# Two-layer network: FFN, recurrent and retention mixing, cross attention, final norm

A Trainium2 kernel in Tile, and a series of changes to it. Each change is traced through the code, then its result is given.

The kernel runs two layers of four phases over 256 tokens held as two blocks of 128: a feed-forward network, a mixing phase with a recurrent and a retention branch, cross attention and a second feed-forward network. Python generators emit the instructions; `Em` interleaves them by an estimated clock, and the tensor engine keeps that emitted order. `Slots` hands out 49 SBUF and 8 PSUM tiles by index, each index being a tag with one buffer, while weights stream through `load_w` and are split into high and low F32R parts for `mm3`. In `norm` a matmul with ones sums squares per token and a `pow` on GpSimd gives the scale. In `rw_chain` the function `solve()` inverts triangular blocks in 31 GpSimd steps and writes them to the DRAM tile `xg`, which `inv()` loads into `W` after `ev_xg`; semaphores follow from the tracked tile accesses.

## The inputs

The reference program's inputs, by name, type and shape:

~~~text
x: float32 [1, 256, 1024]
mem: float32 [1, 256, 1024]
positions: int32 [1, 256]
norm_g: float32 [2, 4, 1024]
ffn_w_in: float32 [2, 2, 1024, 5632]
ffn_w_out: float32 [2, 2, 2816, 1024]
mix_w_in: float32 [2, 1024, 6912]
mix_gate_b: float32 [2, 2, 1024]
shift_mu: float32 [2, 1792]
a_w0: float32 [2, 512]
a_w_up: float32 [2, 64, 512]
a_a0: float32 [2, 512]
a_a_up: float32 [2, 64, 512]
a_g_up: float32 [2, 128, 512]
a_k_k: float32 [2, 512]
a_k_a: float32 [2, 512]
a_r_k: float32 [2, 8, 64]
a_ln: float32 [2, 2, 512]
b_gn: float32 [2, 1024]
w_branch_a: float32 [2, 512, 1024]
w_branch_b: float32 [2, 1024, 1024]
mix_w_out: float32 [2, 1024, 1024]
mem_norm: float32 [2, 1024]
cross_w_q: float32 [2, 1024, 1024]
cross_w_kv: float32 [2, 1024, 2048]
cross_w_o: float32 [2, 1024, 1024]
final_norm: float32 [1024]
~~~

## The kernel

This version passes the check below. Parts that the changes do not touch are left out, as marked.

~~~python
import math
from collections import deque
from contextlib import ExitStack
import numpy as np
import concourse.bass as bass
import concourse.tile as tile
from concourse import bacc, mybir
F32 = mybir.dt.float32
F32R = mybir.dt.float32r
I32 = mybir.dt.int32
AF = mybir.ActivationFunctionType
ALU = mybir.AluOpType
AX = mybir.AxisListType
P = 128
D = 1024
DFF = 2816
DEPTH = 2
CDEC = math.exp(-0.5)
MAGIC = 12582912.0
def make_consts():
    f = np.float32
    i = np.arange(P)
# ... lines 23 to 63 left out
    def __init__(s):
        s.t = math.inf
class Em:
    def __init__(s):
        s.now = 0.0
        s.tasks = []
        s.n = 0
        s.idle = 0.0
    def spawn(s, gen, prio):
        s.n += 1
        s.tasks.append([s.now, prio, s.n, gen])
    def rt(s, t):
        return t[0].t if isinstance(t[0], Event) else t[0]
    def run(s):
        while s.tasks:
# ... lines 79 to 94 left out
            except StopIteration:
                s.tasks.remove(best)
                continue
            best[0] = y if isinstance(y, Event) else s.now + y
class Slots:
    def __init__(s, pool, n, prefix, shape):
        s.pool, s.prefix, s.shape = pool, prefix, shape
        s.free_ = deque(range(n))
        s.used = {}
        s.low = n
        s.names = {}
    def alloc(s, name, dtype=F32, shape=None):
        assert s.free_, (s.prefix, "exhausted", sorted(x[1] for x in s.used.values()))
        i = s.free_.popleft()
        s.low = min(s.low, len(s.free_))
        t = s.pool.tile(list(shape or s.shape), dtype, name=name, tag=f"{s.prefix}{i}")
        s.used[id(t)] = (i, name, t)
        return t
    def free(s, *ts):
        for t in ts:
            i, _, _ = s.used.pop(id(t))
            s.free_.append(i)
class Weights:
    def __init__(s, k, bufs):
        s.k, s.bufs = k, bufs
        s.seq, s.tiles = [], {}
        s.loaded = s.taken = s.done_ = 0
    def fill(s, n=99):
        while s.loaded < min(len(s.seq), s.done_ + min(n, s.bufs)):
            s.tiles[s.loaded] = s.k.load_w(*s.seq[s.loaded][1:])
            s.loaded += 1
    def next(s, key):
        assert s.seq[s.taken][0] == key, (s.seq[s.taken][0], key)
        s.fill()
        t = s.tiles.pop(s.taken)
        s.taken += 1
        return t
    def done(s, n=1):
        s.done_ += n
        s.fill()
class K:
    NW = 7
    NRAW = 5
    NA = 49
    T_XG, T_W = 57000.0, 6000.0
    def __init__(s, ctx, tc, A):
        s.tc, s.nc, s.A = tc, tc.nc, A
        nc = s.nc
        ep = ctx.enter_context
        s.em = Em()
        s.pows = []
        s.const = ep(tc.tile_pool(name="const", bufs=1))
        s.rawp = ep(tc.tile_pool(name="raw", bufs=s.NRAW))
        s.wp = ep(tc.tile_pool(name="wp", bufs=s.NW))
        s.sm = ep(tc.tile_pool(name="sm", bufs=2))
        s.up = ep(tc.tile_pool(name="up", bufs=1))
        s.dram = ep(tc.tile_pool(name="dram", bufs=1, space=bass.MemoryType.DRAM))
        s.ar = Slots(ep(tc.tile_pool(name="ar", bufs=1)), s.NA, "a", (P, 512))
        s.ps = Slots(ep(tc.tile_pool(name="ps", bufs=1, space=bass.MemoryType.PSUM)), 8, "p", (P, 512))
        s.W = Weights(s, s.NW)
        s.setup()
        c = s.const
        s.hT = c.tile([P, 8, 256], F32, name="hT")
        s.gcol = c.tile([P, 112], F32, name="gcol")
        nc.scalar.dma_start(s.gcol, A["gcol"])
        nc.sync.dma_start(s.hT[:, 0:2, :], A["xT"][:, 0:2, :])
        s.ident = c.tile([P, P], F32, name="ident")
        nc.gpsimd.dma_start(s.ident, A["ident"])
        s.cols = c.tile([P, 8], F32, name="cols")
        nc.gpsimd.dma_start(s.cols, A["cols"])
        s.nhalf = c.tile([P, 8], F32, name="nhalf")
        nc.gpsimd.memset(s.nhalf, -0.5)
        s.ones = c.tile([P, P], F32, name="ones")
        nc.gpsimd.memset(s.ones, 1.0)
        s.onesr = c.tile([P, P], F32R, name="onesr")
        nc.gpsimd.tensor_copy(s.onesr, s.ones)
        s.cumr = c.tile([P, P], F32R, name="cumr")
        s.masks = c.tile([P, 2, P], I32, name="masks")
        s.gam = c.tile([P, 2, 2, 8], F32, name="gam")
        s.rot = [c.tile([P, 64], F32, name=f"rot{t}") for t in range(2)]
        s.S0 = c.tile([P, 4, P], F32, name="S0")
    def mm(s, out, l, r, start, stop):
        s.nc.tensor.matmul(out, l, r, start=start, stop=stop)
        n = 1
        for d in r.shape[1:]:
            n *= d
        s.em.now += n * 0.4225 if r.dtype == F32R else max(212.0, n * 1.68)
    def mm3(s, out, ah, al, bh, bl, start, stop):
        s.mm(out, ah, bh, start, False)
        s.mm(out, ah, bl, False, False)
        s.mm(out, al, bh, False, stop)
    def tr(s, out, src):
        s.nc.tensor.transpose(out, src, s.ident)
        s.em.now += 110.0
    def hp(s, gen):
        while True:
            with s.tc.high_priority():
                try:
                    y = next(gen)
                except StopIteration:
                    return
            yield y
    def psneed(s, n):
        while len(s.ps.free_) < n:
            yield 250.0
    def arneed(s, n):
        while len(s.ar.free_) < n:
            yield 250.0
    def split(s, hi, lo, src):
        s.nc.scalar.activation(hi, src, AF.Copy)
        s.nc.vector.tensor_tensor(lo, src, hi.bitcast(F32), ALU.subtract)
    def row(s, ap, name):
        t = s.ar.alloc(name)
        s.nc.gpsimd.dma_start(t, ap.partition_broadcast(P))
        return t
    def load_w(s, view, n, c):
        nc = s.nc
        raw = s.rawp.tile([P, n, c], F32, name="raw", tag="raw")
        wh = s.wp.tile([P, n, c], F32R, name="wh", tag="wh")
        wl = s.wp.tile([P, n, c], F32R, name="wl", tag="wl")
        if s.W.loaded == 0:
            for k in range(n):
                nc.sync.dma_start(raw[:, k:k + 1], view[:, k:k + 1])
            for k in range(n):
                s.split(wh[:, k], wl[:, k], raw[:, k])
            return wh, wl
        nc.sync.dma_start(raw, view)
        s.split(wh, wl, raw)
        return wh, wl
    def pow_(s, out, src, n):
        i = s.nc.gpsimd.tensor_tensor(out, src, s.nhalf[:, :n], ALU.pow)
        s.pows.append((s.em.now, i))
    def behind(s, ins, other):
        s.tc.add_manual_dep(ins.ins, other.ins.name, mybir.DependencyInfo(
            mybir.DependencyClass.NoSync, mybir.DependencyReason.DATA), reason="behind")
    def stats(s, src, n, eps):
        nc = s.nc
        sq = s.ar.alloc("sq0"), s.ar.alloc("sq1")
        ss = s.sm.tile([P, 2], F32, name="ss", tag="ss")
        for i in range(2):
            nc.scalar.activation(sq[i], src[i], AF.Square, accum_out=ss[:, i:i + 1])
        s.ar.free(*sq)
        x = s.sm.tile([P, 1], F32, name="sx", tag="sx")
        nc.vector.tensor_tensor(x, ss[:, 0:1], ss[:, 1:2], ALU.add)
        nc.vector.tensor_scalar(x, x, 1.0 / n, eps, ALU.mult, ALU.add)
        r = s.sm.tile([P, 1], F32, name="rstd", tag="rstd")
        s.pow_(r, x, 1)
        return r
    def wcols(s, key, dram, c0, c):
        v = dram[:, c0:c0 + c].rearrange("(k p) f -> p k f", p=P)
        n = v.shape[1]
        step = 2 if c > 256 else 4
        for k in range(0, n, step):
            s.W.seq.append((key, v[:, k:k + step, :], min(step, n - k), c))
    def wrows(s, key, dram, r0, r):
        v = dram[r0:r0 + r, :].rearrange("(k p) f -> p k f", p=P)
        for k in range(r // P):
            s.W.seq.append((key, v[:, k:k + 1, :], 1, D))
    def unit(s, X, key, K, c, ps):
        k = 0
        while k < K:
            wh, wl = s.W.next(key)
            for j in range(wh.shape[1]):
                if X == s.Xu:
                    yield s.ev_u[k // 2]
                for t in range(2):
                    s.mm3(ps[t][:, :c], *X(t, k), wh[:, j, :], wl[:, j, :], k == 0, k == K - 1)
                yield 0
                k += 1
            s.W.done()
# ... lines 265 to 280 left out
    def acc_t(s, X, key, k0, nk, acc, start):
        for k in range(nk):
            wh, wl = s.W.next(key)
            xh, xl = X(k0 + k)
            for c in range(8):
                cs = slice(c * P, (c + 1) * P)
                s.mm3(acc[c // 2][:, c % 2 * 256:c % 2 * 256 + 256], wh[:, 0, cs], wl[:, 0, cs], xh, xl,
                      start and k == 0 and c % 2 == 0, False)
                if c % 2:
                    yield 0
            s.W.done()
# ... lines 292 to 305 left out
    def acc_chunk(s, X, key, k0, nk, acc, start):
        for k in range(nk):
            wh, wl = s.W.next(key)
            xh, xl = X(k0 + k)
            for t in range(2):
                tok = slice(t * P, (t + 1) * P)
                for n in range(2):
                    cs = slice(n * 512, n * 512 + 512)
                    s.mm3(acc[t][n], xh[:, tok], xl[:, tok], wh[:, 0, cs], wl[:, 0, cs], start and k == 0, False)
                yield 0
            s.W.done()
    def acc_last(s, parts, acc, scale):
        ws = [s.W.next(key) for _, key, _ in parts]
        for t in range(2):
# ... lines 320 to 330 left out
    def new_u(s, l, i):
        uh = s.uh = s.up.tile([P, 8, 256], F32R, name="uh", tag="uh")
        ul = s.ul = s.up.tile([P, 8, 256], F32R, name="ul", tag="ul")
        s.gi = (l * 4 + i) * 8
        s.ev_u = [Event() for _ in range(4)]
        s.ev_st = Event()
        s.Xu = lambda t, k: (uh[:, k, t * P:(t + 1) * P], ul[:, k, t * P:(t + 1) * P])
        s.Xt = lambda k: (uh[:, k, :], ul[:, k, :])
    def prep(s, j):
        with s.tc.high_priority():
            s.prep_u(2 * j)
            s.prep_u(2 * j + 1)
        if s.tail[1] in (0, 3):
            s.prep_ss(j, 12549.0, 5000.0, s.nc.vector)
        else:
            s.prep_ss(j, 6435.0, 3483.0, s.nc.vector)
    def prep_u(s, k):
        nc = s.nc
        g = s.gcol[:, s.gi + k:s.gi + k + 1]
        nc.scalar.activation(s.uh[:, k, :], s.hT[:, k, :], AF.Copy, scale=g)
        nc.vector.scalar_tensor_tensor(s.ul[:, k, :], s.hT[:, k, :], g, s.uh[:, k, :].bitcast(F32), ALU.mult, ALU.subtract)
    def prep_ss(s, j, early, wait, eng):
# ... lines 353 to 355 left out
        with s.tc.high_priority():
            if j == 0:
                s.ss = sq
            else:
                eng.tensor_tensor(s.ss, s.ss, sq, ALU.add)
                s.ar.free(sq)
            if j == 3:
                eng.tensor_tensor(s.ss[:, 0, :], s.ss[:, 0, :], s.ss[:, 1, :], ALU.add)
                s.em.spawn(s.norm(s.ss, s.ev_st, early, wait), 1)
        s.ev_u[j].t = s.em.now + 3990.0
    def norm(s, ss, ev, early, wait):
        nc = s.nc
        yield early
        yield from s.psneed(1)
        b = s.ps.alloc("rb")
        for t in range(2):
            s.mm(b[:, t * P:(t + 1) * P], ss[:, 0, t * P:(t + 1) * P], s.ones, True, True)
        s.ar.free(ss)
        x = s.sm.tile([P, 2], F32, name="rx", tag="rx")
        dh = s.ar.alloc("diagh", F32R, (P, 256))
        dl = s.ar.alloc("diagl", F32R, (P, 256))
        rb = s.sm.tile([P, 256], F32, name="rb", tag="rb")
        hf = s.sm.tile([P, 2], F32, name="rhf", tag="rhf")
        r = s.sm.tile([P, 2], F32, name="rst", tag="rst")
        with s.tc.high_priority():
            nc.vector.tensor_scalar(x, b[:, 0:2 * P:P], 4.0 / D, 4e-6, ALU.mult, ALU.add)
            s.pow_(hf, x, 2)
            for t in range(2):
                c, o = hf[:, t:t + 1], slice(t * P, (t + 1) * P)
                nc.scalar.activation(dh[:, o], s.ident, AF.Copy, scale=c)
                nc.vector.scalar_tensor_tensor(dl[:, o], s.ident, c, dh[:, o].bitcast(F32), ALU.mult, ALU.subtract)
        s.ps.free(b)
        nc.vector.tensor_scalar(r, hf, 2.0, None, ALU.mult)
        s.rhf = [hf[:, t:t + 1] for t in range(2)]
        s.rst = [r[:, t:t + 1] for t in range(2)]
        yield wait
        yield from s.psneed(1)
        b = s.ps.alloc("rb")
        s.mm(b[:, 0:256], s.onesr, dh, True, False)
        s.mm(b[:, 0:256], s.onesr, dl, False, True)
        s.ar.free(dh, dl)
        with s.tc.high_priority():
            nc.scalar.activation(rb, b[:, 0:256], AF.Copy)
        s.ps.free(b)
        s.rb = rb.unsqueeze(1).broadcast_to([P, 2, 256])
        ev.t = s.em.now + 947.0
    def start(s):
        nc = s.nc
        with s.tc.manual_schedule(engines={nc.vector.engine, nc.scalar.engine}):
# ... lines 405 to 411 left out
            for j in range(4):
# ... lines 413 to 415 left out
                if j < 3:
                    nc.sync.dma_start(s.hT[:, 2 * j + 2:2 * j + 4, :], s.A["xT"][:, 2 * j + 2:2 * j + 4, :])
            nc.scalar.activation(s.gcol[:, 64:96], s.gcol[:, 64:96], AF.Copy, scale=0.5)
        for j in range(4):
            s.prep_ss(j, 11414.0, 6590.0, nc.gpsimd)
            s.ev_u[j].t = 0.0
    def hl(s, src, name):
        hi = s.ar.alloc(name + "h", F32R, (P, 2, 256))
        lo = s.ar.alloc(name + "l", F32R, (P, 2, 256))
        s.split(hi, lo, src.rearrange("p (c t) -> p c t", c=2))
        return hi, lo
    def pair(s, name):
        return [(s.ar.alloc(name + "h", F32R, (P, 2, 256)), s.ar.alloc(name + "l", F32R, (P, 2, 256))) for _ in range(2)]
    def pairs(s, pr):
        return lambda k: tuple(x[:, k % 2, :] for x in pr[k // 2])
    def transp(s, src, t, pr):
        b = s.ps.alloc("tp")
        for i in range(4):
            s.tr(b[:, i * P:(i + 1) * P], src[:, i * P:(i + 1) * P])
        bv = b.rearrange("p (a t) -> p a t", a=4)
        for j in range(2):
            hi, lo = (x[:, :, t * P:(t + 1) * P] for x in pr[j])
            s.split(hi, lo, bv[:, 2 * j:2 * j + 2, :])
        s.ps.free(b)
    def ffn_w(s, l, f):
        win, wout = s.A["ffn_w_in"][l, f], s.A["ffn_w_out"][l, f]
        prev = None
        for c0 in range(0, DFF, 512):
            c = min(512, DFF - c0)
            s.wcols("g", win, c0, c)
            s.wcols("u", win, DFF + c0, c)
            if prev is not None:
                s.wrows("o", wout, prev, 512)
            prev = c0
        s.wrows("o", wout, prev, DFF - prev)
    def ffn(s):
# ... lines 452 to 458 left out
        for c0 in range(0, DFF, 512):
# ... lines 460 to 496 left out
            if pend:
# ... lines 498 to 502 left out
                X = s.pairs(pend)
# ... lines 504 to 513 left out
        X = s.pairs(pend)
# ... lines 515 to 550 left out
    def setup(s):
        for l in range(DEPTH):
            s.ffn_w(l, 0)
            s.mix_w(l)
            s.cross_w(l)
            s.ffn_w(l, 1)
    def main(s):
        s.phases = [(l, i) for l in range(DEPTH) for i in range(4)]
        s.new_u(0, 0)
        s.start()
        for n, (l, i) in enumerate(s.phases):
            s.tail = s.phases[n + 1] if n + 1 < len(s.phases) else None
            if i == 1:
                yield from s.mix(l)
            elif i == 2:
                yield from s.cross(l)
            else:
                yield from s.ffn()
    def next_norm(s):
        s.new_u(*s.tail)
    def fin(s, acc, scale):
        def done(j):
            v = s.nc.vector
# ... lines 574 to 586 left out
    def mix_w(s, l):
        A = s.A
# ... lines 589 to 610 left out
        s.wrows("mo", A["mix_w_out"][l], 0, D)
    def evac(s, ps, name, free=True):
        out = []
        for t in range(2):
            z = s.ar.alloc(name)
            s.nc.scalar.activation(z, ps[t], AF.Copy, scale=s.rst[t])
            s.ps.free(ps[t])
            out.append(z)
        return out
    def col(s, i, p0=0, p1=P):
        return s.cols[p0:p1, i:i + 1]
    def mix(s, l):
        nc, A = s.nc, s.A
        em = s.em
        X = s.Xu
        def two():
            yield from s.psneed(2)
            return [s.ps.alloc("z"), s.ps.alloc("z")]
        smu = A["shift_mu"][l]
        rows = {n: s.row(a, n) for n, a in (("muk", smu[512:1024]), ("kkr", A["a_k_k"][l]), ("kar", A["a_k_a"][l]),
                                            ("mur", smu[0:512]), ("muv", smu[1024:1536]))}
        ps = yield from two()
        yield from s.unit(X, "lo", 8, 256, ps)
        if l == 0:
            cum = s.ar.alloc("cum")
            nc.gpsimd.dma_start(cum[:, 0:P], A["cum"])
            nc.gpsimd.tensor_copy(s.cumr, cum[:, 0:P])
            s.ar.free(cum)
            nc.gpsimd.dma_start(s.masks, A["masks"])
            nc.gpsimd.dma_start(s.gam, A["gam"])
            nc.gpsimd.memset(s.S0, 0.0)
        R = s.R = {"rows": rows}
        for n in ("w", "a", "k", "r", "v", "bq", "bk", "bv", "ya", "yb", "S0", "sol", "gv", "bon", "xg"):
            R["ev_" + n] = Event()
        em.spawn(s.hp(s.rw_low(l, ps)), 3)
        ps = yield from two()
        yield from s.unit(X, "ak", 8, 512, ps)
        yield s.ev_st
        em.spawn(s.hp(s.rw_k(l, s.evac(ps, "zk"))), 3)
        ps = yield from two()
        yield from s.unit(X, "ar", 8, 512, ps)
        em.spawn(s.rw_r(l, s.evac(ps, "zr")), 3)
        ps = yield from two()
        yield from s.unit(X, "av", 8, 512, ps)
        em.spawn(s.rw_v(l, s.evac(ps, "zv")), 3)
        em.spawn(s.hp(s.rw_chain(l)), 2)
        for nm, q in (("bq", 0), ("bk", 1)):
            ps = yield from two()
            yield from s.unit(X, nm, 8, 512, ps)
            em.spawn(s.ret_rot(nm, q, ps), 4)
        R["bv"] = [[], []]
        for n in range(2):
            ps = yield from two()
            yield from s.unit(X, "bv", 8, 512, ps)
            s.ret_v(s.evac(ps, "bv"))
        R["ev_bv"].t = em.now + 4150.0
        em.spawn(s.ret_chain(l), 4)
        R["bg"] = [[], []]
        for n in range(2):
# ... lines 670 to 674 left out
        s.ev_mem = Event()
        em.spawn(s.mem_prep(l), 5)
        thB = yield from s.gates(l, "gB", 1, two)
        yield R["ev_yb"]
        yb = R["yb"][0] + R["yb"][1]
        pv = lambda x: x.rearrange("p (c t) -> p c t", c=2)
        for n in range(2):
            ps = yield from two()
            yield from s.unit_k(s.pairs(yb), "brB", 8, 4, ps)
            for i in range(2):
                m = thB[n * 2 + i]
# ... lines 686 to 744 left out
    def rw_low(s, l, ps):
        nc, A, R = s.nc, s.A, s.R
        v, act = nc.vector, nc.scalar
        mu = s.sm.tile([P, 3], F32, name="mul", tag="mul")
# ... lines 749 to 791 left out
        s.ar.free(d, *zt)
        act.activation(lt[0][0:64, 0:256], lt[0][0:64, 0:256], AF.Tanh)
        act.activation(lt[2][:, 0:256], lt[2][:, 0:256], AF.Tanh, scale=0.5)
        v.tensor_scalar(lt[2][:, 0:256], lt[2][:, 0:256], 0.5, 0.5, ALU.mult, ALU.add)
        lh, ll = ([s.ar.alloc(n, F32R, (P, 256)) for _ in range(3)] for n in ("lth", "ltl"))
        for i, n in enumerate(nr):
            s.split(lh[i][0:n], ll[i][0:n], lt[i][0:n, 0:256])
        s.ar.free(*lt)
        yield 11153.0
        tw, twr, R["ta"], R["g"] = [], [], [], []
        tm = s.ar.alloc("tm")
        for t in range(2):
            tok = slice(t * P, (t + 1) * P)
            yield from s.psneed(3)
            b = [s.ps.alloc("low") for _ in range(3)]
            for i, n in enumerate(nr):
                s.mm3(b[i], lh[i][0:n, tok], ll[i][0:n, tok], uh[i][0:n], ul[i][0:n], True, True)
            w = s.ar.alloc("tw")
            act.activation(w, b[0], AF.Tanh, scale=0.5)
            tw.append(w)
            o = slice(64 - 64 * t, P - 64 * t)
            act.activation(tm[o], b[0][o], AF.Tanh, scale=0.5)
            wh, wl = (s.ar.alloc(n, F32R, (P, 512)) for n in ("twh", "twl"))
            s.split(wh, wl, w)
            twr.append((wh, wl))
            a = s.ar.alloc("ta")
            act.activation(a, b[1], AF.Tanh, scale=0.5)
            R["ta"].append(a)
            g = s.ar.alloc("g")
            act.activation(g, b[2], AF.Copy)
            R["g"].append(g)
            s.ps.free(*b)
        s.ar.free(*uh, *ul, *lh, *ll)
        R["ev_a"].t = s.em.now + 1151.0
        yield 13071.0
        E = R["E"] = [[], []]
        hc = 0.5 * CDEC
        yield from s.psneed(1)
        pd = s.ps.alloc("dsc")
        for b in range(4):
            s.mm(pd[:, b * P:(b + 1) * P], tm[:, b * P:(b + 1) * P], s.ones, True, True)
        s.ar.free(tm)
        R["dsc"] = s.sm.tile([P, 4], F32, name="dsc", tag="dsce")
        act.activation(R["dsc"], pd[:, 0:4 * P:P], AF.Exp, scale=-hc, bias=s.col(3))
        s.ps.free(pd)
        for t in range(2):
            yield from s.psneed(1)
            b = s.ps.alloc("cum")
            for i in range(2):
                s.mm(b, s.cumr, twr[t][i], i == 0, i == 1)
            s.ar.free(*twr[t])
            e = [s.ar.alloc(f"E{i}") for i in range(3)]
            v.tensor_tensor(e[2], b, tw[t], ALU.subtract)
            act.activation(e[0], b, AF.Exp, scale=-hc, bias=s.col(0))
            act.activation(e[1], b, AF.Exp, scale=hc, bias=s.col(1))
            act.activation(e[2], e[2], AF.Exp, scale=-hc, bias=s.col(2))
            s.ps.free(b)
            s.ar.free(tw[t])
            E[t] = e
        R["ev_w"].t = s.em.now + 4387.0
    def shift(s, z):
        nc = s.nc
        zs = [s.ar.alloc("zs") for _ in range(2)]
        nc.gpsimd.memset(zs[0][0:1, :], 0.0)
        q = nc.sync
        q.dma_start(zs[1][0:1, :], z[0][127:128, :])
        for t in range(2):
            q.dma_start(zs[t][1:113, :], z[t][0:112, :])
            q.dma_start(zs[t][113:128, :], z[t][112:127, :])
        return zs
    def shift_mix(s, z, zs, mu):
        v = s.nc.vector
        for t in range(2):
            v.tensor_tensor(zs[t], zs[t], z[t], ALU.subtract)
            v.tensor_tensor(zs[t], zs[t], mu, ALU.mult)
            v.tensor_tensor(z[t], z[t], zs[t], ALU.add)
            s.ar.free(zs[t])
        s.ar.free(mu)
    def heads(s, ap):
        return ap.rearrange("p (h d) -> p h d", h=8)
    def bc(s, ap, n):
        return ap.unsqueeze(2).broadcast_to([P, ap.shape[1], n])
    def red8(s, src, name, nh=8):
        o = s.sm.tile([P, nh], F32, name=name, tag=name)
        s.nc.vector.tensor_reduce(o, src.rearrange("p (h d) -> p h d", h=nh), AX.X, ALU.add)
        return o
    def rw_k(s, l, k):
# ... lines 879 to 884 left out
        for t in range(2):
# ... lines 886 to 892 left out
            rn = s.sm.tile([P, 8], F32, name="krn", tag="krn")
# ... lines 894 to 910 left out
        T = R["T"] = [{}, {}]
        R["be"], R["ka"] = [], []
        for t in range(2):
            E = R["E"][t]
# ... lines 915 to 930 left out
        R["ev_k"].t = s.em.now + 1580.0
    def tr4(s, src, name):
        b = s.ps.alloc("tp")
        for i in range(4):
            s.tr(b[:, i * P:(i + 1) * P], src[:, i * P:(i + 1) * P])
        o = s.ar.alloc(name, F32, (P, 4, P))
        s.nc.scalar.activation(o, b.rearrange("p (a t) -> p a t", a=4), AF.Copy)
        s.ps.free(b)
        return o
# ... lines 940 to 997 left out
    def scores(s, lT, rT):
        b = [s.ps.alloc("sc") for _ in range(2)]
        for pr in range(4):
            for q in range(2):
                o = 64 * q
                s.mm(b[q][:, pr * P:(pr + 1) * P], lT[o:o + 64, pr, :], rT[o:o + 64, pr, :], True, True)
        return b
    def mask_evac(s, out, b, m):
        i32 = lambda x: x.bitcast(I32)
        x = b.rearrange("p (h t) -> p h t", h=4) if len(m.shape) == 3 else b.rearrange("p (h c t) -> p h c t", h=2, c=2)
        s.nc.vector.tensor_tensor(i32(out), i32(x), m, ALU.bitwise_and)
        s.ps.free(b)
    def rw_chain(s, l):
        nc, A, R, em = s.nc, s.A, s.R, s.em
        v, act = nc.vector, nc.scalar
        yield R["ev_k"]
        T = R["T"]
        U = [None, None]
        ug = s.dram.tile([64, 32, 32], F32, name="ug", tag="ug")
        xg = s.dram.tile([64, 32, 32], F32, name="xg", tag="xg")
        ugv = ug.rearrange("(t a q b) i j -> t b i q a j", t=2, a=4, q=2)
        for t in range(2):
# ... lines 1020 to 1022 left out
            for q in range(2):
                act.activation(U[t][q], b[q].rearrange("p (h t) -> p h t", h=4), AF.Copy)
                s.ps.free(b[q])
            for k in range(4):
                for q in range(2):
                    nc.sync.dma_start(ugv[t, k][:, q], U[t][q][32 * k:32 * k + 32, :, 32 * k:32 * k + 32])
            yield 970.0
        us = [s.ar.alloc("us", F32, (P, 16, 32)) for _ in range(2)]
        xs = s.ar.alloc("xs", F32, (P, 16, 32))
        tm = s.ar.alloc("tm", F32, (P, 16, 32))
        nc.gpsimd.dma_start(xs, A["x0"])
        nc.gpsimd.tensor_tensor(tm[:, 0:2, 0:29], xs[:, 0:2, 2:3].broadcast_to([P, 2, 29]),
                                xs[:, 2:3, 3:32].broadcast_to([P, 2, 29]), ALU.mult)
        for i in range(2):
            for q in range(2):
                nc.sync.dma_start(us[i][q * 64:(q + 1) * 64], ug[:, 16 * i:16 * i + 16, :])
        def solve():
            for k in range(31):
                yield max(0.0, t_sol + 13400.0 + 1160.0 * k - em.now)
                nr, w = k // 2 + 1, 31 - k
                row = us[k // 16][:, k % 16:k % 16 + 1, k + 1:32].broadcast_to([P, nr, w])
                xc = xs[:, 0:nr, k:k + 1].broadcast_to([P, nr, w])
                i = nc.gpsimd.tensor_tensor(tm[:, 0:nr, 0:w], xc, row, ALU.mult)
                old = [x for x in s.pows if x[0] <= em.now - 4000.0]
                if old:
                    s.behind(i, old[-1][1])
                nc.gpsimd.tensor_tensor(xs[:, 0:nr, k + 1:32], xs[:, 0:nr, k + 1:32], tm[:, 0:nr, 0:w], ALU.add)
            xgv = xg.rearrange("p (r q) j -> q p r j", q=2)
            for q in range(2):
                nc.gpsimd.dma_start(xgv[q], xs[q * 64:(q + 1) * 64])
            s.ar.free(tm, xs, *us)
            R["ev_xg"].t = em.now
        t_sol = em.now
        em.spawn(s.hp(solve()), 2)
        R["ev_sol"].t = em.now
        t_sol = em.now
        KQ, QB = ([[None, None], [None, None]] for _ in range(2))
        yield R["ev_r"]
        def late(t):
            al, q, ka = (T[t][n] for n in ("al", "q", "ka"))
            yield from s.psneed(2)
            yield from s.arneed(2)
            b = s.scores(T[t]["be"], q)
            s.ar.free(T[t]["be"])
            for o in range(2):
                QB[t][o] = s.ar.alloc("S", F32, (P, 4, P))
                s.mask_evac(QB[t][o], b[o], s.masks[:, 1:2, :].broadcast_to([P, 4, P]))
            yield from s.arneed(6)
            kh, kl = (s.ar.alloc(n, F32R, (P, 4, P)) for n in ("kh", "kl"))
# ... lines 1072 to 1080 left out
            for i in range(2):
# ... lines 1082 to 1085 left out
                for pr in range(2):
                    for n, (x, y) in enumerate(((kh, 0), (kh, 1), (kl, 0))):
                        for o in range(2):
                            p0, p1 = 64 * o, 64 * o + 64
                            s.mm(b[o][:, pr * 256:pr * 256 + 256], x[p0:p1, 2 * i + pr, :],
                                 mv[i][y][p0:p1, pr].rearrange("p c t -> p (c t)"), n == 0, n == 2)
                s.em.now -= 650.0
                for o in range(2):
                    x = s.ar.alloc("S", F32, (P, 2, 2, P))
                    s.mask_evac(x, b[o], s.masks.unsqueeze(1).broadcast_to([P, 2, 2, P]))
                    KQ[t][o].append(x)
            s.ar.free(kh, kl, *mv[0], *mv[1])
# ... lines 1098 to 1103 left out
        W = []
        def r_sum(t):
            vc = R["v"][t]
            b = s.ps.alloc("R")
            for hd in range(8):
                if t == 1 and hd % 2 == 0:
                    s.mm(ps2(b, hd // 2), T[1]["al"][:, hd // 2, :], s.S0[:, hd // 2, :], True, False)
                s.mm(hs(b, hd), kq(t, hd, 0), hs(vc, hd), t == 0, t == 0 or hd % 2 == 1)
            rr = s.ar.alloc("R")
            act.activation(rr, b, AF.Copy)
            s.ps.free(b)
            return rr
        def inv():
            yield R["ev_xg"]
            yield max(0.0, t_sol + s.T_XG - em.now)
            yield from s.arneed(3)
            xgw = xg.rearrange("(t h k) i j -> t k i h j", t=2, k=4)
            for t in range(2):
                W.append(s.ar.alloc("W", F32, (P, 8, 64)))
                nc.gpsimd.memset(W[t], 0.0)
                for k in range(4):
                    o = 32 * (k % 2)
                    q = nc.sync
                    s.tc.keep_in_program_order(q.dma_start(W[t][32 * k:32 * k + 32, :, o:o + 32], xgw[t, k]))
            xq = s.ar.alloc("XQ", F32, (P, 16, 32))
            yield s.T_W
            for t in range(2):
                v.transpose(xq[:, 8 * t:8 * t + 8, :], W[t][:, :, 0:32])
            yield 3500.0
            for f in range(2):
                yield from s.psneed(2)
                b = [s.ps.alloc("iv") for _ in range(2)]
                for t in range(2):
                    for hd in range(8):
                        n = 8 * t + hd
                        for g in range(2):
                            a0, a1, b1 = 64 * g, 64 * g + 32, 64 * g + 64
                            if f == 0:
                                s.mm(b[g][a1:b1, n * 32:n * 32 + 32], U[t][hd % 2][a0:a1, hd // 2, a1:b1], xq[a0:a1, n, :], True, True)
                            else:
                                s.mm(b[g][a0:a1, n * 32:n * 32 + 32], xq[a1:b1, n, :], W[t][a1:b1, hd, 32:64], True, True)
                em.now -= 32 * 160.0
                if f == 0:
                    act.activation(xq[32:64], b[0][32:64].rearrange("p (a j) -> p a j", j=32), AF.Copy)
                    v.tensor_copy(xq[96:128], b[1][96:128].rearrange("p (a j) -> p a j", j=32))
                else:
                    for t in range(2):
                        act.activation(W[t][0:32, :, 32:64], b[0][0:32, 256 * t:256 * t + 256].rearrange("p (a j) -> p a j", j=32), AF.Copy)
                        v.tensor_copy(W[t][64:96, :, 32:64], b[1][64:96, 256 * t:256 * t + 256].rearrange("p (a j) -> p a j", j=32))
                s.ps.free(*b)
                yield 4000.0
            s.ar.free(xq)
        yield from s.psneed(1)
        r0 = r_sum(0)
        yield from late(1)
        yield from inv()
        for t in range(2):
            vc = R["v"][t]
            if t:
                yield 3000.0
                yield from s.psneed(1)
            rr = r_sum(1) if t else r0
            if t:
                yield 4000.0
            sa = s.ar.alloc("SA")
            for k in range(2):
                p0, p1 = 64 * k, 64 * k + 64
                if k:
                    yield 4000.0
                    yield from s.psneed(1)
                    g = s.ps.alloc("G")
                    for hd in range(8):
                        s.mm(hs(g, hd)[p0:p1], U[t][hd % 2][0:p0, hd // 2, p0:p1], hs(sa, hd)[0:p0], True, True)
                    v.tensor_tensor(rr[p0:p1], rr[p0:p1], g[p0:p1], ALU.add)
                    s.ps.free(g)
                    yield 4000.0
                yield from s.psneed(1)
                b = s.ps.alloc("SA")
                for hd in range(8):
                    s.mm(hs(b, hd)[p0:p1], W[t][p0:p1, hd, :], hs(rr, hd)[p0:p1], True, True)
                act.activation(sa[p0:p1], b[p0:p1], AF.Copy)
                s.ps.free(b)
            s.ar.free(rr, W[t], *U[t])
            yield 5000.0
            if t == 0:
                yield from s.psneed(1)
                b = s.ps.alloc("St")
                for pr in range(4):
                    s.mm(ps2(b, pr), ps2(R["be"][0], pr), ps2(sa, pr), True, False)
                    s.mm(ps2(b, pr), ps2(R["ka"][0], pr), ps2(vc, pr), False, True)
                bv = b.rearrange("p (a i) -> p a i", a=4)
                for o in (0, 64):
                    dsc = R["dsc"][o:o + 64, :].unsqueeze(2).broadcast_to([64, 4, 64])
                    v.tensor_tensor(s.S0[o:o + 64, :, o:o + 64], bv[o:o + 64, :, o:o + 64], dsc, ALU.mult)
                s.ps.free(b)
                s.ar.free(R["be"][0], R["ka"][0])
            yield from s.psneed(1)
            b = s.ps.alloc("Y")
            for hd in range(8):
                if t == 1 and hd % 2 == 0:
                    s.mm(ps2(b, hd // 2), T[1]["q"][:, hd // 2, :], s.S0[:, hd // 2, :], True, False)
                s.mm(hs(b, hd), QB[t][hd % 2][:, hd // 2, :], hs(sa, hd), t == 0, False)
                s.mm(hs(b, hd), kq(t, hd, 1), hs(vc, hd), False, t == 0 or hd % 2 == 1)
            if t == 1:
                s.ar.free(T[1]["al"], T[1]["q"])
            y = s.ar.alloc("y")
            act.activation(y, b, AF.Square)
            ss = s.red8(y, "yss")
            v.tensor_scalar(ss, ss, 1.0 / 64, 64e-5, ALU.mult, ALU.add)
            rn = s.sm.tile([P, 8], F32, name="yrn", tag="yrn")
            s.pow_(rn, ss, 8)
            v.tensor_tensor(s.heads(y), s.heads(b), s.bc(rn, 64), ALU.mult)
            s.ps.free(b)
            v.tensor_tensor(y, y, R["G1"][t], ALU.mult)
            v.tensor_tensor(y, y, R["C1"][t], ALU.add)
            s.ar.free(sa, vc, R["G1"][t], R["C1"][t], *QB[t], *KQ[t][0], *KQ[t][1])
            em.spawn(s.ya_tr(t, y), 2)
            if t == 0:
                pass
    def ya_tr(s, t, y):
        yield 12753.0
        yield from s.psneed(1)
        if t == 0:
            s.R["ya"] = s.pair("yaT")
        s.transp(y, t, s.R["ya"])
        s.ar.free(y)
        if t == 1:
            s.R["ev_ya"].t = s.em.now + 4002.0
    def ret_rot(s, nm, q, ps):
# ... lines 1233 to 1235 left out
        for t in range(2):
            gm = s.sm.tile([P, 8], F32, name="gm", tag="gm" + nm)
# ... lines 1238 to 1259 left out
    def ret_v(s, z):
        nc, R = s.nc, s.R
        v = nc.vector
        for t in range(2):
            m = s.red8(z[t], "bvm", 4)
            v.tensor_scalar(m, m, 1.0 / 128, None, ALU.mult)
            zv = z[t].rearrange("p (h d) -> p h d", h=4)
            v.tensor_tensor(zv, zv, s.bc(m, 128), ALU.subtract)
            R["bv"][t].append(z[t])
    def ret_g(s, l, n, ps):
        nc, R = s.nc, s.R
        gn = s.row(s.A["b_gn"][l, n * 512:(n + 1) * 512], "gn")
        for t in range(2):
            th = s.ar.alloc("bg")
            nc.scalar.activation(th, ps[t], AF.Tanh, scale=s.rhf[t])
            nc.vector.scalar_tensor_tensor(th, th, 1.0, ps[t], ALU.add, ALU.mult)
            s.ps.free(ps[t])
            nc.vector.scalar_tensor_tensor(th, th, s.rhf[t], gn, ALU.mult, ALU.mult)
            R["bg"][t].append(th)
        s.ar.free(gn)
    def ret_chain(s, l):
# ... lines 1281 to 1287 left out
        S = {}
# ... lines 1289 to 1303 left out
        for hf in range(2):
            ys = []
            for t in range(2):
# ... lines 1307 to 1316 left out
                rn = s.sm.tile([P, 4], F32, name="brn", tag="brn")
# ... lines 1318 to 1324 left out
    def yb_tr(s, hf, ys):
        R = s.R
# ... lines 1327 to 1339 left out
    def cross_w(s, l):
        A = s.A
        for n in range(2):
            s.wcols("xq", A["cross_w_q"][l], 512 * n, 512)
        s.wcols("xv", A["cross_w_kv"][l], D + 512, 512)
        s.wrows("xo", A["cross_w_o"][l], 0, D)
    def mem_t(s):
# ... lines 1347 to 1363 left out
        x = s.sm.tile([P, 2], F32, name="mx", tag="rx")
        r = s.sm.tile([P, 2], F32, name="mr", tag="rhf")
# ... lines 1366 to 1383 left out
        s.rbm = s.dram.tile([P, 256], F32, name="rbmd", tag="rbmd")
# ... lines 1385 to 1407 left out
    def mem_v(s, n):
        mh, ml = s.memT
        Xv = lambda t, k: (mh[k // 2][:, k % 2, t * P:(t + 1) * P], ml[k // 2][:, k % 2, t * P:(t + 1) * P])
        yield from s.psneed(2)
        ps = [s.ps.alloc("z"), s.ps.alloc("z")]
        yield from s.unit(Xv, "xv", 8, 512, ps)
        for mb in range(2):
            s.vv[mb][n] = s.hl(ps[mb], "xv")
            s.ps.free(ps[mb])
    def cross(s, l):
# ... lines 1418 to 1425 left out
        for n in range(2):
# ... lines 1427 to 1432 left out
            if n == 0:
                yield s.ev_st
                x = s.sm.tile([P, 2], F32, name="xsc", tag="xsc")
# ... lines 1436 to 1453 left out
    def x_scores(s, n, qT, kT, sc, pT, ev):
# ... lines 1455 to 1458 left out
        for t in range(2):
# ... lines 1460 to 1466 left out
            mx = s.sm.tile([P, 2], F32, name="xmx", tag="xmx")
            v.tensor_reduce(mx, bv, AX.X, ALU.max)
            nb = s.sm.tile([P, 2], F32, name="xnb", tag="xnb")
            v.tensor_scalar(nb, mx, sc[t], -1.0, ALU.mult, ALU.mult)
            e = s.ar.alloc("xp")
            sm = s.sm.tile([P, 2], F32, name="xsm", tag="xsm")
# ... lines 1473 to 1475 left out
            r = s.sm.tile([P, 2], F32, name="xr", tag="xr")
# ... lines 1477 to 1506 left out
    def rotary(s):
# ... lines 1508 to 1515 left out
        pi = s.sm.tile([P, 2], I32, name="pi", tag="pi", bufs=1)
        nc.gpsimd.dma_start(pi, s.A["positions"][0].rearrange("(t p) -> p t", p=P))
        pf = s.sm.tile([P, 2], F32, name="pf", tag="pf", bufs=1)
# ... lines 1519 to 1525 left out
        def red(x):
            v.tensor_scalar(y, x, MAGIC, MAGIC, ALU.add, ALU.subtract)
            v.tensor_tensor(x, x, y, ALU.subtract)
# ... lines 1529 to 1548 left out
def body(ctx, tc, A, pieces):
    k = K(ctx, tc, A)
    k.pieces = pieces
    k.em.spawn(k.main(), 9)
    k.em.spawn(k.rotary(), 8)
    k.em.spawn(k.mem_t(), 8)
    with tc.manual_schedule(engines={k.nc.tensor.engine}):
        k.em.run()
    return k
_INS = ("positions", "ffn_w_in", "ffn_w_out", "mix_w_in", "shift_mu",
        "a_w0", "a_w_up", "a_a0", "a_a_up", "a_g_up", "a_k_k", "a_k_a", "a_r_k", "a_ln", "b_gn",
        "w_branch_a", "w_branch_b", "mix_w_out", "cross_w_q", "cross_w_kv", "cross_w_o", "final_norm")
def laid_out(inputs):
    tr = lambda a: np.asarray(a)[0].T.reshape(8, P, 256).transpose(1, 0, 2)
    cols = [np.asarray(inputs[n]).reshape(-1, P).T for n in ("norm_g", "mix_gate_b", "mem_norm")]
    return {"xT": tr(inputs["x"]), "memT": tr(inputs["mem"]), "gcol": np.concatenate(cols, 1)}
def kernel(**inputs):
# ... lines 1566 to 1570 left out
    for group in ({n: inputs[n] for n in _INS}, laid_out(inputs), consts):
        for n, a in group.items():
            a = np.ascontiguousarray(a)
            arrays[f"in_{n}"] = a
            A[n] = nc.dram_tensor(f"in_{n}", a.shape, mybir.dt.from_np(a.dtype), kind="ExternalInput").ap()
    A["out"] = nc.dram_tensor("out_0", (1, 256, D), F32, kind="ExternalOutput").ap()
# ... lines 1577 to 1582 left out
~~~

## The check

Each version is built for the chip and then run in the instruction-level simulator with its race detector on. The run must end, and the outputs must be finite and agree with the reference within bounds. A version can fail by a data race (a PSUM bank conflict among them), a semaphore race, a deadlock, NaN or inf, wrong values, a read of memory that it has not written, or a refusal by the build. The simulator fills memory that was never written with NaN and refuses most reads of bytes that still belong to an earlier tile. Tile gives a tile its slot at its first write; tiles of one tag take their slots in the order in which the code first writes them, while other ready work may be reordered; a deadlock over slots is found when the kernel is built.

## Change 1, to the kernel above

~~~diff
--- before.py
+++ after.py
@@ -142,7 +142,6 @@
         nc = s.nc
         ep = ctx.enter_context
         s.em = Em()
-        s.pows = []
         s.const = ep(tc.tile_pool(name="const", bufs=1))
         s.rawp = ep(tc.tile_pool(name="raw", bufs=s.NRAW))
         s.wp = ep(tc.tile_pool(name="wp", bufs=s.NW))
@@ -222,11 +221,7 @@
         s.split(wh, wl, raw)
         return wh, wl
     def pow_(s, out, src, n):
-        i = s.nc.gpsimd.tensor_tensor(out, src, s.nhalf[:, :n], ALU.pow)
-        s.pows.append((s.em.now, i))
-    def behind(s, ins, other):
-        s.tc.add_manual_dep(ins.ins, other.ins.name, mybir.DependencyInfo(
-            mybir.DependencyClass.NoSync, mybir.DependencyReason.DATA), reason="behind")
+        s.nc.gpsimd.tensor_tensor(out, src, s.nhalf[:, :n], ALU.pow)
     def stats(s, src, n, eps):
         nc = s.nc
         sq = s.ar.alloc("sq0"), s.ar.alloc("sq1")
@@ -369,7 +364,7 @@
         yield from s.psneed(1)
         b = s.ps.alloc("rb")
         for t in range(2):
-            s.mm(b[:, t * P:(t + 1) * P], ss[:, 0, t * P:(t + 1) * P], s.ones, True, True)
+            s.mm(b[:, t:t + 1], ss[:, 0, t * P:(t + 1) * P], s.ones[:, 0:1], True, True)
         s.ar.free(ss)
         x = s.sm.tile([P, 2], F32, name="rx", tag="rx")
         dh = s.ar.alloc("diagh", F32R, (P, 256))
@@ -640,7 +635,7 @@
             nc.gpsimd.dma_start(s.gam, A["gam"])
             nc.gpsimd.memset(s.S0, 0.0)
         R = s.R = {"rows": rows}
-        for n in ("w", "a", "k", "r", "v", "bq", "bk", "bv", "ya", "yb", "S0", "sol", "gv", "bon", "xg"):
+        for n in ("w", "a", "k", "r", "v", "bq", "bk", "bv", "ya", "yb", "S0", "sol", "gv", "bon"):
             R["ev_" + n] = Event()
         em.spawn(s.hp(s.rw_low(l, ps)), 3)
         ps = yield from two()
@@ -1036,24 +1031,15 @@
         for i in range(2):
             for q in range(2):
                 nc.sync.dma_start(us[i][q * 64:(q + 1) * 64], ug[:, 16 * i:16 * i + 16, :])
-        def solve():
-            for k in range(31):
-                yield max(0.0, t_sol + 13400.0 + 1160.0 * k - em.now)
-                nr, w = k // 2 + 1, 31 - k
-                row = us[k // 16][:, k % 16:k % 16 + 1, k + 1:32].broadcast_to([P, nr, w])
-                xc = xs[:, 0:nr, k:k + 1].broadcast_to([P, nr, w])
-                i = nc.gpsimd.tensor_tensor(tm[:, 0:nr, 0:w], xc, row, ALU.mult)
-                old = [x for x in s.pows if x[0] <= em.now - 4000.0]
-                if old:
-                    s.behind(i, old[-1][1])
-                nc.gpsimd.tensor_tensor(xs[:, 0:nr, k + 1:32], xs[:, 0:nr, k + 1:32], tm[:, 0:nr, 0:w], ALU.add)
-            xgv = xg.rearrange("p (r q) j -> q p r j", q=2)
-            for q in range(2):
-                nc.gpsimd.dma_start(xgv[q], xs[q * 64:(q + 1) * 64])
-            s.ar.free(tm, xs, *us)
-            R["ev_xg"].t = em.now
-        t_sol = em.now
-        em.spawn(s.hp(solve()), 2)
+        for k in range(31):
+            nr, w = k // 2 + 1, 31 - k
+            row = us[k // 16][:, k % 16:k % 16 + 1, k + 1:32].broadcast_to([P, nr, w])
+            xc = xs[:, 0:nr, k:k + 1].broadcast_to([P, nr, w])
+            nc.gpsimd.tensor_tensor(tm[:, 0:nr, 0:w], xc, row, ALU.mult)
+            nc.gpsimd.tensor_tensor(xs[:, 0:nr, k + 1:32], xs[:, 0:nr, k + 1:32], tm[:, 0:nr, 0:w], ALU.add)
+        xgv = xg.rearrange("p (r q) j -> q p r j", q=2)
+        for q in range(2):
+            nc.gpsimd.dma_start(xgv[q], xs[q * 64:(q + 1) * 64])
         R["ev_sol"].t = em.now
         t_sol = em.now
         KQ, QB = ([[None, None], [None, None]] for _ in range(2))
@@ -1114,16 +1100,16 @@
             s.ps.free(b)
             return rr
         def inv():
-            yield R["ev_xg"]
             yield max(0.0, t_sol + s.T_XG - em.now)
             yield from s.arneed(3)
+            s.ar.free(tm, xs, *us)
             xgw = xg.rearrange("(t h k) i j -> t k i h j", t=2, k=4)
             for t in range(2):
                 W.append(s.ar.alloc("W", F32, (P, 8, 64)))
                 nc.gpsimd.memset(W[t], 0.0)
                 for k in range(4):
                     o = 32 * (k % 2)
-                    q = nc.sync
+                    q = nc.sync if k % 2 else nc.scalar
                     s.tc.keep_in_program_order(q.dma_start(W[t][32 * k:32 * k + 32, :, o:o + 32], xgw[t, k]))
             xq = s.ar.alloc("XQ", F32, (P, 16, 32))
             yield s.T_W
~~~

The change inlines the `solve()` loop, drops `pows`, `behind` and `ev_xg`, frees `tm`, `xs` and `us` in `inv()`, splits the `W` loads over two queues, and narrows the `norm` matmuls to one column. Two things are to be checked: whether `s.ar` has slots for every allocation until that later free, and whether the `tensor_scalar` into `x` reads only columns of `b` that the matmuls wrote.

`T_XG` is 57000.0, while the replaced `solve()` set its last step at 13400.0 + 1160.0 × 30 = 48200.0 after `t_sol`. The four indices of `tm`, `xs` and the two `us` now stay out of the 49 in `s.ar` until `inv()` has passed `T_XG` and `arneed(3)`. That hold belongs to `mix`, phase `i == 1`. It governs when `alloc` may hand out an index and touches no byte of `b`.

In `norm`, `s.mm(b[:, t:t + 1], ss[:, 0, t * P:(t + 1) * P], s.ones[:, 0:1], True, True)` writes column 0 for t = 0 and column 1 for t = 1. The vector engine then reads `b[:, 0:2 * P:P]`, which names columns 0 and 128. No instruction writes column 128 of this `rb` tile, and column 1, with the second block's sums, goes unread.

`start()` calls `prep_ss` with j = 3 and so spawns `norm` in phase 0. Its `tensor_scalar` into `x` reads the unwritten column, and that read needs nothing from `mix`. On a chip, leftover bank data would become the second block's scale.

Verdict: it reads memory that it has not written, or goes out of bounds.

Result: the version read memory that it had not written, or went out of bounds.

~~~text
RuntimeError: Attempt to read data for psum tensor rb_341 (id: 6) accessed memory that's partially uninitialized
~~~

## Change 2, to the kernel above

~~~diff
--- before.py
+++ after.py
@@ -1031,8 +1031,6 @@
         xs = s.ar.alloc("xs", F32, (P, 16, 32))
         tm = s.ar.alloc("tm", F32, (P, 16, 32))
         nc.gpsimd.dma_start(xs, A["x0"])
-        nc.gpsimd.tensor_tensor(tm[:, 0:2, 0:29], xs[:, 0:2, 2:3].broadcast_to([P, 2, 29]),
-                                xs[:, 2:3, 3:32].broadcast_to([P, 2, 29]), ALU.mult)
         for i in range(2):
             for q in range(2):
                 nc.sync.dma_start(us[i][q * 64:(q + 1) * 64], ug[:, 16 * i:16 * i + 16, :])
@@ -1123,7 +1121,7 @@
                 nc.gpsimd.memset(W[t], 0.0)
                 for k in range(4):
                     o = 32 * (k % 2)
-                    q = nc.sync
+                    q = nc.sync if k % 2 else nc.scalar
                     s.tc.keep_in_program_order(q.dma_start(W[t][32 * k:32 * k + 32, :, o:o + 32], xgw[t, k]))
             xq = s.ar.alloc("XQ", F32, (P, 16, 32))
             yield s.T_W
~~~

The change removes the early `tensor_tensor` from `xs` into `tm` and issues the `W` loads alternately from `nc.scalar` and `nc.sync`. Two things are to be checked: whether `tm`, first written inside `solve()`, gets its slot there and is read only where written, and whether everything the `nc.scalar` loads wait for can finish without an instruction placed behind them on that engine.

Step k of `solve()` writes `tm[:, 0:nr, 0:w]` with nr = k // 2 + 1 and w = 31 - k, and the add of that step reads the same range: [0:1, 0:31] at k = 0, [0:16, 0:1] at k = 30. The removed instruction wrote [0:2, 0:29], which step 2 rewrites before its add. `alloc` took the index of `tm` from `free_`, and `s.ar.free(tm, xs, *us)` returns it after step 30, so no other tile of that tag comes between. The first multiply waits for the tag's previous tile, whose index was returned earlier, and `tm` gets its slot there.

The loads need the memset of `W[t]` and both writes to `xg`. `solve()` sets `R["ev_xg"].t` after those writes, and `inv()` yields on it first. Behind them stand the adds, `us`, `ug`, `act.activation(U[t][q], ...)` and the uses of the tiles that held these tags before, all written earlier. An instruction is ordered after those it depends on, so the scalar producers sit ahead of the loads on `nc.scalar`, and nothing behind them is needed.

Verdict: it passes the check.

Result: the version passed the check.

## Change 3, to the kernel above

~~~diff
--- before.py
+++ after.py
@@ -369,7 +369,7 @@
         yield from s.psneed(1)
         b = s.ps.alloc("rb")
         for t in range(2):
-            s.mm(b[:, t * P:(t + 1) * P], ss[:, 0, t * P:(t + 1) * P], s.ones, True, True)
+            s.mm(b[:, t:t + 1], ss[:, 0, t * P:(t + 1) * P], s.ones[:, 0:1], True, True)
         s.ar.free(ss)
         x = s.sm.tile([P, 2], F32, name="rx", tag="rx")
         dh = s.ar.alloc("diagh", F32R, (P, 256))
@@ -378,7 +378,7 @@
         hf = s.sm.tile([P, 2], F32, name="rhf", tag="rhf")
         r = s.sm.tile([P, 2], F32, name="rst", tag="rst")
         with s.tc.high_priority():
-            nc.vector.tensor_scalar(x, b[:, 0:2 * P:P], 4.0 / D, 4e-6, ALU.mult, ALU.add)
+            nc.vector.tensor_scalar(x, b[:, 0:2], 4.0 / D, 4e-6, ALU.mult, ALU.add)
             s.pow_(hf, x, 2)
             for t in range(2):
                 c, o = hf[:, t:t + 1], slice(t * P, (t + 1) * P)
~~~

The change narrows the two `norm` matmuls to one column of `s.ones` each, writing adjacent columns of `b`, and makes `tensor_scalar` read `b[:, 0:2]`. Two things are to be checked: whether column 0 of `b` keeps its sum when the second matmul starts in the same bank, and whether columns 0 and 1 hold the sums of the two token blocks in the order `hf` is used.

The tile `b` has 512 F32 columns, 2048 bytes, one bank. Both matmuls pass `start` True: the first writes column 0, the second column 1. The Trainium skill, "PSUM — Partial Sum Buffer", says that such a matmul clears the has-written bits of the bank on the quadrants it touches, not the data, and that the vector engine can still read that data. Each sum is a group of one matmul, so no later matmul adds to column 0 and finds its bit cleared. Column 0 keeps its sum.

A matmul gives `lhsT.T @ rhs`. The stationary operand `ss[:, 0, t * P:(t + 1) * P]` has 128 tokens as columns, and `s.ones[:, 0:1]` sums over its partitions, so row p of column t belongs to token 128t + p. `b[:, 0:2]` carries columns 0 and 1 into `x`, and `pow_(hf, x, 2)` works element by element. The loop pairs `hf[:, t:t + 1]` with `slice(t * P, (t + 1) * P)`, and `s.rst` indexes the same way. The two columns read are the two written, in block order.

Verdict: it passes the check.

Result: the version passed the check.

## Change 4, to the kernel above

~~~diff
--- before.py
+++ after.py
@@ -1031,8 +1031,6 @@
         xs = s.ar.alloc("xs", F32, (P, 16, 32))
         tm = s.ar.alloc("tm", F32, (P, 16, 32))
         nc.gpsimd.dma_start(xs, A["x0"])
-        nc.gpsimd.tensor_tensor(tm[:, 0:2, 0:29], xs[:, 0:2, 2:3].broadcast_to([P, 2, 29]),
-                                xs[:, 2:3, 3:32].broadcast_to([P, 2, 29]), ALU.mult)
         for i in range(2):
             for q in range(2):
                 nc.sync.dma_start(us[i][q * 64:(q + 1) * 64], ug[:, 16 * i:16 * i + 16, :])
~~~

The change removes the early `tensor_tensor` that multiplied parts of `xs` into `tm` before the `us` loads. Two things are to be checked: whether every element of `tm` that an add in `solve()` reads was written by the multiply of its own step, and whether `tm` can take its slot at that first multiply, given the `behind` dependency and the earlier tile of its tag.

In `solve()`, step k has nr = k // 2 + 1 and w = 31 - k. Its multiply writes `tm[:, 0:nr, 0:w]`, and its add takes exactly `tm[:, 0:nr, 0:w]` into `xs[:, 0:nr, k + 1:32]`, also w wide. The removed instruction filled [0:2, 0:29]; steps 0 and 1 read only row 0 after writing it 31 and 30 wide, and step 2 writes all of [0:2, 0:29] before its add. No add reads an element that its own step did not write.

`tm` now takes its slot at the multiply of step 0. `Slots.alloc` gave it an index that an earlier `free` had put back, and the index returns only at `s.ar.free(tm, xs, *us)` after step 30, so the tag's next tile is written later. The release that the multiply waits for belongs to a tile handed back before `tm` existed. `behind` adds an edge to `old[-1][1]`, a pow already recorded in `s.pows` at least 4000.0 earlier, and no pow touches `tm`. Every wait points back in the code, so no circle over the slot can close.

Verdict: it passes the check.

Result: the version passed the check.

## Change 5, to the kernel above

~~~diff
--- before.py
+++ after.py
@@ -1123,7 +1123,7 @@
                 nc.gpsimd.memset(W[t], 0.0)
                 for k in range(4):
                     o = 32 * (k % 2)
-                    q = nc.sync
+                    q = nc.sync if k % 2 else nc.scalar
                     s.tc.keep_in_program_order(q.dma_start(W[t][32 * k:32 * k + 32, :, o:o + 32], xgw[t, k]))
             xq = s.ar.alloc("XQ", F32, (P, 16, 32))
             yield s.T_W
~~~

The change issues the `W` loads with even `k` from `nc.scalar` instead of `nc.sync`, still under `keep_in_program_order`. Two things are to be checked: whether everything those loads wait for, including the writes to `xg`, can finish without an instruction placed behind them on `nc.scalar`, and whether loads on both queues are ordered after the memset of `W[t]` and before its readers.

`solve()` sets `R["ev_xg"].t` after both `nc.gpsimd.dma_start(xgv[q], xs[q * 64:(q + 1) * 64])`, and `inv()` opens with `yield R["ev_xg"]`, so both writes to `xg` precede the loads in the code. Behind them stand 31 multiplies and adds, the `us` loads, `ug`, `act.activation(U[t][q], ...)` on the scalar engine, and the uses of the tiles that held these tags before, all written earlier; each `behind` edge names a pow already in `s.pows`. An instruction is ordered after those it depends on, so the scalar producers lie ahead of the loads on `nc.scalar`. The loads need nothing placed behind them.

`nc.gpsimd.memset(W[t], 0.0)` covers the whole tile before its four loads. Load k fills partitions 32k to 32k + 31 and columns o to o + 31 with o = 32 * (k % 2), so no two share a byte and the two queues may finish in either order. The readers, `v.transpose` and the matmuls on `W[t]`, come later and wait on each load's own completion. The Trainium skill, "DMA: Bandwidth & Descriptors", states that the full 16 means all data landed.

Verdict: it passes the check.

Result: the version passed the check.

## Change 6, on top of change 5

~~~diff
--- before.py
+++ after.py
@@ -142,7 +142,6 @@
         nc = s.nc
         ep = ctx.enter_context
         s.em = Em()
-        s.pows = []
         s.const = ep(tc.tile_pool(name="const", bufs=1))
         s.rawp = ep(tc.tile_pool(name="raw", bufs=s.NRAW))
         s.wp = ep(tc.tile_pool(name="wp", bufs=s.NW))
@@ -222,11 +221,7 @@
         s.split(wh, wl, raw)
         return wh, wl
     def pow_(s, out, src, n):
-        i = s.nc.gpsimd.tensor_tensor(out, src, s.nhalf[:, :n], ALU.pow)
-        s.pows.append((s.em.now, i))
-    def behind(s, ins, other):
-        s.tc.add_manual_dep(ins.ins, other.ins.name, mybir.DependencyInfo(
-            mybir.DependencyClass.NoSync, mybir.DependencyReason.DATA), reason="behind")
+        s.nc.gpsimd.tensor_tensor(out, src, s.nhalf[:, :n], ALU.pow)
     def stats(s, src, n, eps):
         nc = s.nc
         sq = s.ar.alloc("sq0"), s.ar.alloc("sq1")
@@ -378,7 +373,7 @@
         hf = s.sm.tile([P, 2], F32, name="rhf", tag="rhf")
         r = s.sm.tile([P, 2], F32, name="rst", tag="rst")
         with s.tc.high_priority():
-            nc.vector.tensor_scalar(x, b[:, 0:2 * P:P], 4.0 / D, 4e-6, ALU.mult, ALU.add)
+            nc.vector.tensor_scalar(x, b[:, 0:2], 4.0 / D, 4e-6, ALU.mult, ALU.add)
             s.pow_(hf, x, 2)
             for t in range(2):
                 c, o = hf[:, t:t + 1], slice(t * P, (t + 1) * P)
@@ -640,7 +635,7 @@
             nc.gpsimd.dma_start(s.gam, A["gam"])
             nc.gpsimd.memset(s.S0, 0.0)
         R = s.R = {"rows": rows}
-        for n in ("w", "a", "k", "r", "v", "bq", "bk", "bv", "ya", "yb", "S0", "sol", "gv", "bon", "xg"):
+        for n in ("w", "a", "k", "r", "v", "bq", "bk", "bv", "ya", "yb", "S0", "sol", "gv", "bon"):
             R["ev_" + n] = Event()
         em.spawn(s.hp(s.rw_low(l, ps)), 3)
         ps = yield from two()
@@ -829,10 +824,10 @@
         yield from s.psneed(1)
         pd = s.ps.alloc("dsc")
         for b in range(4):
-            s.mm(pd[:, b * P:(b + 1) * P], tm[:, b * P:(b + 1) * P], s.ones, True, True)
+            s.mm(pd[:, b:b + 1], tm[:, b * P:(b + 1) * P], s.ones[:, 0:1], True, True)
         s.ar.free(tm)
         R["dsc"] = s.sm.tile([P, 4], F32, name="dsc", tag="dsce")
-        act.activation(R["dsc"], pd[:, 0:4 * P:P], AF.Exp, scale=-hc, bias=s.col(3))
+        act.activation(R["dsc"], pd[:, 0:4], AF.Exp, scale=-hc, bias=s.col(3))
         s.ps.free(pd)
         for t in range(2):
             yield from s.psneed(1)
@@ -1036,24 +1031,15 @@
         for i in range(2):
             for q in range(2):
                 nc.sync.dma_start(us[i][q * 64:(q + 1) * 64], ug[:, 16 * i:16 * i + 16, :])
-        def solve():
-            for k in range(31):
-                yield max(0.0, t_sol + 13400.0 + 1160.0 * k - em.now)
-                nr, w = k // 2 + 1, 31 - k
-                row = us[k // 16][:, k % 16:k % 16 + 1, k + 1:32].broadcast_to([P, nr, w])
-                xc = xs[:, 0:nr, k:k + 1].broadcast_to([P, nr, w])
-                i = nc.gpsimd.tensor_tensor(tm[:, 0:nr, 0:w], xc, row, ALU.mult)
-                old = [x for x in s.pows if x[0] <= em.now - 4000.0]
-                if old:
-                    s.behind(i, old[-1][1])
-                nc.gpsimd.tensor_tensor(xs[:, 0:nr, k + 1:32], xs[:, 0:nr, k + 1:32], tm[:, 0:nr, 0:w], ALU.add)
-            xgv = xg.rearrange("p (r q) j -> q p r j", q=2)
-            for q in range(2):
-                nc.gpsimd.dma_start(xgv[q], xs[q * 64:(q + 1) * 64])
-            s.ar.free(tm, xs, *us)
-            R["ev_xg"].t = em.now
-        t_sol = em.now
-        em.spawn(s.hp(solve()), 2)
+        for k in range(31):
+            nr, w = k // 2 + 1, 31 - k
+            row = us[k // 16][:, k % 16:k % 16 + 1, k + 1:32].broadcast_to([P, nr, w])
+            xc = xs[:, 0:nr, k:k + 1].broadcast_to([P, nr, w])
+            nc.gpsimd.tensor_tensor(tm[:, 0:nr, 0:w], xc, row, ALU.mult)
+            nc.gpsimd.tensor_tensor(xs[:, 0:nr, k + 1:32], xs[:, 0:nr, k + 1:32], tm[:, 0:nr, 0:w], ALU.add)
+        xgv = xg.rearrange("p (r q) j -> q p r j", q=2)
+        for q in range(2):
+            nc.gpsimd.dma_start(xgv[q], xs[q * 64:(q + 1) * 64])
         R["ev_sol"].t = em.now
         t_sol = em.now
         KQ, QB = ([[None, None], [None, None]] for _ in range(2))
@@ -1114,9 +1100,9 @@
             s.ps.free(b)
             return rr
         def inv():
-            yield R["ev_xg"]
             yield max(0.0, t_sol + s.T_XG - em.now)
             yield from s.arneed(3)
+            s.ar.free(tm, xs, *us)
             xgw = xg.rearrange("(t h k) i j -> t k i h j", t=2, k=4)
             for t in range(2):
                 W.append(s.ar.alloc("W", F32, (P, 8, 64)))
~~~

The change inlines `solve()`, drops `pows`, `behind` and `ev_xg`, frees `tm`, `xs` and `us` in `inv()`, narrows the `dsc` matmuls and their read, and makes `norm` read `b[:, 0:2]`. Two things are to be checked: whether columns 0 and 1 of `b` hold the sums of the two token blocks, and whether `s.ar` has slots for every allocation until the later free.

The `norm` matmuls are still `s.mm(b[:, t * P:(t + 1) * P], ss[:, 0, t * P:(t + 1) * P], s.ones, True, True)`. `s.ones` has 128 columns of 1.0, so t = 0 puts the sums of tokens 0 to 127 into every one of columns 0 to 127, and t = 1 puts those of tokens 128 to 255 into columns 128 to 255. `b[:, 0:2]` takes columns 0 and 1, both from t = 0. `x[:, 0]` equals `x[:, 1]`, and `hf` repeats in the same way.

The t = 1 halves of `dh` and `dl`, and `s.rhf[1]` and `s.rst[1]`, therefore scale token 128 + p by the norm of token p. Columns 0 and 1 were both written, so the read is not refused, and each `norm` from phase 0 on carries the error.

The `dsc` edit agrees with itself: four matmuls write columns 0 to 3 and `pd[:, 0:4]` reads them. Holding four of the 49 `s.ar` indices longer could delay or stop an `alloc` but changes no value. The second token block comes out wrong.

Verdict: it gives wrong values.

Result: the version gave wrong values.

~~~text
output 0 (1, 256, 1024): relative error 4.556e-01 (under 2e-2 is asked for); farthest at (0, 163, 2): -17.908550262451172 for 21.332101821899414
~~~
